# A change to a kernel

A Trainium2 kernel in raw Bass. Each change is traced through the code before it is run; then its result is given, and at the end why.

## The inputs

From the reference program:

~~~python
D_MODEL = 1024
BATCH = 1
SEQ = 512
DEPTH = 2
MEM_LEN = 256
D_FF = 2816
FFN_RES = 0.5
EPS = 1e-6
MIX_W = D_MODEL
CONV_W = D_MODEL // 4
CONV_LEN = 3
HG_HEAD_DIM = 64
HG_W = 3 * D_MODEL // 8
HG_HEADS = HG_W // HG_HEAD_DIM
HG_EXP_CLIP = 80.0
RW_HEAD_DIM = 64
RW_W = MIX_W - CONV_W - HG_W
RW_HEADS = RW_W // RW_HEAD_DIM
RW_DECAY_RANK = 64
RW_A_RANK = 64
RW_G_RANK = 128
RW_PROJ = 3 * RW_W + RW_DECAY_RANK + RW_A_RANK + RW_G_RANK
RW_SPLITS = (RW_W, 2 * RW_W, 3 * RW_W, 3 * RW_W + RW_DECAY_RANK, 3 * RW_W + RW_DECAY_RANK + RW_A_RANK)
RW_DECAY_SCALE = 0.606531
RW_GN_EPS = 64e-5
CONV_PROJ = 3 * CONV_W
HG_PROJ = 4 * HG_W
IN_W = CONV_PROJ + HG_PROJ + RW_PROJ
CHUNK = 64
XA_HEADS = 4
XA_HEAD_DIM = D_MODEL // XA_HEADS
DEPTH_2 = 1
A_HEADS = 4
A_QK_DIM = 64
A_V_DIM = 2 * A_QK_DIM
B_HEADS = 4
B_HEAD_DIM = 64
DILATED_PATTERNS = ((128, 1), (512, 4), (2048, 16))
DILATED_BLK = 128
C_HEADS = 4
C_HEAD_DIM = 64
IDX_HEADS = 8
IDX_DIM = 64
TOPK_MAX = 256
def setup_inputs(seed=0):
    out = dict(first_inputs(seed))
    for name, value in second_inputs(seed + 1).items():
        if name != "x":
            out[name + "_2"] = value
    return out
def setup_inputs(seed=0):
    import zlib
    import numpy as np
    out = dict(_drawn_inputs(seed))
    spreads = {}
    factors = {'conv_b': 3.071,
     'hgrn_lb_logits': 6.726,
     'hgrn_norm': 4.168,
     'rwkv_k_k': 6.96,
     'rwkv_ln_w': 4.694,
     'xattn_norm': 8.0,
     'mem_norm': 7.561,
     'ffn2_norm': 3.686,
     'lam_q1_2': 5.905,
     'lam_k1_2': 5.002,
     'norm_mem_2': 5.256,
     'norm_memkv_2': 3.691,
     'conv_b_2': 11.724,
     'lam_q2_2': 3.824,
     'lam_k2_2': 3.001}
    for name, (base, spread) in spreads.items():
        noise = np.random.default_rng([zlib.crc32(name.encode()), seed]).standard_normal(out[name].shape)
        drawn = base * np.exp(spread * noise) if base else spread * noise
        out[name] = jnp.asarray(drawn.astype(out[name].dtype))
    for name, factor in factors.items():
        out[name] = (out[name] * factor).astype(out[name].dtype)
    return out
~~~

## The kernel

This version passes the check below. Parts that the changes do not touch are left out, as marked.

~~~python
from contextlib import ExitStack, contextmanager
import math
import numpy as np
import concourse.bass as bass
from concourse import mybir
F32 = mybir.dt.float32
F32R = mybir.dt.float32r
I32 = mybir.dt.int32
ALU = mybir.AluOpType
ACT = mybir.ActivationFunctionType
AX = mybir.AxisListType
P = 128
D = 1024
S = 512
# ... lines 15 to 19 left out
C = 64
# ... lines 21 to 33 left out
LEVELS = (1, 2, 4, 8, 16, 32)
# ... lines 35 to 64 left out
    two = lambda m: np.concatenate([m, m], 0).astype(np.float32)
# ... lines 66 to 95 left out
        first, last = min(s.num for s in sems), max(s.num for s in sems)
# ... lines 97 to 106 left out
class Core:
    def __init__(self, nc, held):
        self.nc = nc
        at = (nc.sbuf_base + 31) // 32 * 32
# ... lines 111 to 157 left out
        self.ps = held.enter_context(nc.psum_tensor("ps", [P, 8, 512], F32))
        self.loaded = [held.enter_context(nc.semaphore(f"loaded{j}")) for j in range(RING)]
        self.n_loaded = [0] * RING
        self.rows = nc.dram_tensor("bias_rows", (HEADS, REACH), F32, kind="Internal").ap()
# ... lines 162 to 164 left out
    def c(self, name):
        return self.const[:, CONST[name][0]:CONST[name][0] + CONST[name][1]]
    def v1(self, name, k):
        at = self.layer * NV1 + VEC1[name][0] + k
# ... lines 169 to 173 left out
    def load_block(self, sp, j, block):
        rows, row, width = block
# ... lines 176 to 180 left out
def rms_norm(core, src, gain, n_tok=S, dst=None, parts=None):
# ... lines 182 to 185 left out
    with stage(nc, "squared", "summed", "rooted", "inverted", "scaled", "upper", "lower") as (
# ... lines 187 to 205 left out
        def _(dve):
# ... lines 207 to 209 left out
            for k in range(KD):
                to = whole[:, k, :] if parts else dst(k)
# ... lines 212 to 217 left out
class Stream:
    def __init__(self, core, halved, parted, used):
        self.core, self.halved, self.parted, self.used = core, halved, parted, used
        self.plan, self.values = [], []
        self.slot, self.before = [], []
    def add(self, part):
# ... lines 224 to 232 left out
        core, total = self.core, len(self.plan)
# ... lines 234 to 240 left out
        core.ahead = []
# ... lines 242 to 247 left out
        core, j, width = self.core, self.slot[n], self.plan[n][2]
# ... lines 249 to 253 left out
        core, j, width = self.core, self.slot[n], self.plan[n][2]
# ... lines 255 to 259 left out
    def some(self, pe, n, tiles, x, out, ready=None, aside=None, opens=True, closes=True):
        core, j = self.core, self.slot[n]
        pe.wait_ge(self.parted, n + 1)
        for k in tiles:
# ... lines 264 to 268 left out
            hi, lo = core.w_hi[j][:, k * P:(k + 1) * P], core.w_lo[j][:, k * P:(k + 1) * P]
# ... lines 270 to 294 left out
        self.core, self.sems = core, dict(zip(names, sems))
# ... lines 296 to 300 left out
        base = self.given[name]
# ... lines 302 to 306 left out
        self.base, self.no = phase.take("squared", KD), phase.take("summed", 1)
# ... lines 308 to 311 left out
        ph, core = self.phase, self.phase.core
# ... lines 313 to 317 left out
        ph, core = self.phase, self.phase.core
# ... lines 319 to 328 left out
        ph, core = self.phase, self.phase.core
# ... lines 330 to 332 left out
        ph, core = self.phase, self.phase.core
# ... lines 334 to 336 left out
        ph, core = self.phase, self.phase.core
# ... lines 338 to 347 left out
        self.columns = phase.core.small[:, 104:108]
    def scalar(self, act, k):
        super().scalar(act, k)
        ph, core = self.phase, self.phase.core
# ... lines 352 to 355 left out
        ph, core = self.phase, self.phase.core
# ... lines 357 to 365 left out
        ph, core = self.phase, self.phase.core
# ... lines 367 to 369 left out
        ph, core = self.phase, self.phase.core
# ... lines 371 to 376 left out
        ph, core = self.phase, self.phase.core
# ... lines 378 to 380 left out
        ph, core = self.phase, self.phase.core
        act.wait_ge(ph["step"], 2)
        act.activation(core.total2, core.total2, ACT.Sqrt, bias=core.eps(),
                       scale=1.0 / D).then_inc(ph["rooted2"], 1)
# ... lines 385 to 389 left out
        ph, core = self.phase, self.phase.core
# ... lines 391 to 398 left out
        ph, core = self.phase, self.phase.core
# ... lines 400 to 405 left out
        core = self.phase.core
# ... lines 407 to 424 left out
        self.phase, self.core, self.blocks, self.banks, self.norm = phase, phase.core, its_blocks, banks, norm
# ... lines 426 to 454 left out
        self.base = phase.take("mixed", self.pairs)
# ... lines 456 to 481 left out
        ph, core, p = self.phase, self.core, self.base + i // 2
        self.done(dve, i)
        ps = core.ps[:, self.bank(i), :]
# ... lines 485 to 496 left out
class ConvGated(Part):
# ... lines 498 to 500 left out
        self.base = phase.take("raw_in", self.n)
# ... lines 502 to 541 left out
    def taps(self, dve, i):
        ph, n = self.phase, self.base + i
        raw, to = self.raw[:, n % 4, :], self.conv[:, n % 4, :]
# ... lines 545 to 554 left out
        ph, core, k = self.phase, self.core, p - self.base // 2
# ... lines 556 to 559 left out
        ph, core, n = self.phase, self.core, self.base + i
# ... lines 561 to 580 left out
        self.base, self.first_banks = phase.take("added", KD), first_banks
# ... lines 582 to 598 left out
        ph, core = self.phase, self.core
# ... lines 600 to 612 left out
        self.base = phase.take(self.told, self.n)
# ... lines 614 to 631 left out
class Values(Part):
    def __init__(self, phase, its_blocks, x, tok_tiles, dst, bank_of, columns, columned, first_banks=None):
        super().__init__(phase, its_blocks, ())
        self.columns, self.columned = columns, columned
        self.x, self.tok_tiles, self.dst, self.bank_of, self.first_banks = x, tok_tiles, dst, bank_of, first_banks
        self.base = phase.take("copied", 2 * tok_tiles)
    def tensor_all(self, pe):
        ph, core = self.phase, self.core
        for n in range(self.n):
# ... lines 641 to 645 left out
            for t in range(self.tok_tiles):
                out = core.ps[:, self.bank_of(g, t), :]
                for k in range(2):
                    x_hi, x_lo = [x[:, 2 * b + k, t * P:(t + 1) * P] for x in self.x]
                    hi, lo = (a[slot][:, k * 512:(k + 1) * 512] for a in (core.w_hi, core.w_lo))
# ... lines 651 to 654 left out
    def vector_all(self, dve, beside=None):
# ... lines 656 to 667 left out
class MixIn(Project):
    slots, AHEAD, LORA = 3, 2, 3
    def __init__(self, phase, io, layer, norm, first_banks):
        core = phase.core
# ... lines 672 to 693 left out
        ph, core = self.phase, self.core
# ... lines 695 to 729 left out
        ph, core = self.phase, self.core
# ... lines 731 to 791 left out
    def vector_aside(self, dve, i, link):
        ph, core, p = self.phase, self.core, self.core.big
# ... lines 794 to 821 left out
                dve.tensor_tensor_scan(three(self.b)[:, m], core.c("runs"), three(self.t2)[:, m], 0.0, ALU.mult,
                                       ALU.add).then_inc(ph["cum"], 1)
# ... lines 824 to 846 left out
        if i in (18, 20):
# ... lines 848 to 850 left out
            for back in (1, 2):
                to = acc[:, n, back:S]
# ... lines 853 to 860 left out
class Recurrence:
    TURN_V, TURN_K, SCORES, UPDATES, INSIDE, ACROSS = 9, 10, 11, 12, 24, 25
    def __init__(self, phase, mix):
        core = phase.core
        self.phase, self.core, self.mix = phase, core, mix
# ... lines 866 to 878 left out
        at = (4 * m + c // 2) % 8 * C
        return self.core.ps[half(h), 4 + c % 2 + m // 2 * 2, at:at + C]
    def tensor(self, pe, i):
        ph, ps = self.phase, self.core.ps
# ... lines 883 to 896 left out
        if n is not None and not late:
# ... lines 898 to 905 left out
            for m, h, c in SYSTEMS:
                cols = slice(c * C, (c + 1) * C)
# ... lines 908 to 935 left out
        ph, ps = self.phase, self.core.ps
# ... lines 937 to 956 left out
    def differences(self, dve, n):
        ph, size = self.phase, LEVELS[n]
        cut = lambda a: a.rearrange("p (n s t) -> p n s t", s=2, t=size)
# ... lines 960 to 965 left out
    def form(self, dve, n):
        ph = self.phase
        cut = lambda a: a.rearrange("p (n s t) -> p n s t", s=2, t=LEVELS[n])
# ... lines 969 to 972 left out
    def pick(self, dve, n):
        ph, ps = self.phase, self.core.ps
# ... lines 975 to 980 left out
        size = LEVELS[n - 1] if n else C
# ... lines 982 to 984 left out
        for bank in range(4):
            to = later(self.att[:, bank * 384:(bank + 1) * 384])
# ... lines 987 to 989 left out
    def vector(self, dve, i, link):
# ... lines 991 to 998 left out
        row = lambda a, m: a[:, m * S:(m + 1) * S]
# ... lines 1000 to 1006 left out
        if 22 <= i < 25:
            m = i - 22
            dve.tensor_tensor_scan(row(self.state, m), row(self.falls, m), row(self.core.scr[:, 3, :], m), 0.0, ALU.mult,
                                   ALU.add).then_inc(ph["h_carried"], 1)
# ... lines 1011 to 1014 left out
class Select:
# ... lines 1016 to 1020 left out
        core = phase.core
        self.phase, self.core = phase, core
# ... lines 1023 to 1041 left out
        at = (i - self.SCORES) * self.PER_BLOCK
        return range(at, at + self.PER_BLOCK) if 0 <= at < self.n_parts else ()
    def tensor(self, pe, i):
        ph, core, ps = self.phase, self.core, self.core.ps
# ... lines 1046 to 1062 left out
        ph, ps = self.phase, self.core.ps
# ... lines 1064 to 1070 left out
    def vector(self, dve, i):
        ph, core, n_rounds = self.phase, self.core, TOPK // 8
# ... lines 1073 to 1077 left out
        for n in self.now(i):
# ... lines 1079 to 1087 left out
            else:
                dve.scalar_tensor_tensor(work, part, weight, work, ALU.mult, ALU.add).then_inc(ph["weighed_up"], 1)
        maxed, out = [[ph[f"{name}{k}"] for k in range(3)] for name in ("maxed", "out")]
        if i == self.ROUNDS:
            dve.wait_ge(ph["weighed_up"], self.n_parts)
            for k in range(1, QT):
                at = self.work[:, k - 1, k * P:(k + 1) * P]
                dve.tensor_tensor(at, at, core.c("behind"), ALU.add).then_inc(ph["hidden_behind"], 1)
        n = i - self.ROUNDS
        if 0 <= n < n_rounds:
# ... lines 1098 to 1103 left out
            for k in range(1, QT):
                row = self.work[:, k - 1, 0:(k + 1) * P]
                dve.wait_ge(maxed[k - 1], n + 1)
                dve.match_replace(row, self.best[:, k - 1, :], row, TAKEN).then_inc(out[k - 1], 1)
        if n == n_rounds - 1:
            for k in range(1, QT):
                row = self.work[:, k - 1, 0:(k + 1) * P]
                dve.wait_ge(out[k - 1], n_rounds)
                dve.tensor_scalar(row, row, -2e38, NEG, ALU.is_ge, ALU.mult).then_inc(ph["left_over"], 1)
# ... lines 1113 to 1142 left out
class Memory:
    def __init__(self, phase, dram, gain):
        self.phase, self.core, self.dram, self.gain = phase, phase.core, dram, gain
# ... lines 1146 to 1149 left out
        self.row, self.columns = self.core.big[:, 18, 0:MEM], self.core.big[:, 18, MEM:MEM + 2]
# ... lines 1151 to 1155 left out
    def vector_joins(self, dve):
        ph = self.phase
        dve.wait_ge(ph["mem_squared"], 1)
        for n, half_width in enumerate((4 * MEM, 2 * MEM, MEM)):
            if n:
                dve.wait_ge(ph["mem_joined"], n)
            dve.tensor_tensor(self.squares[:, 0:half_width], self.squares[:, 0:half_width],
                              self.squares[:, half_width:2 * half_width], ALU.add).then_inc(ph["mem_joined"], 1)
    def tensor_sum(self, pe):
        ph, ps = self.phase, self.core.ps
# ... lines 1166 to 1188 left out
class Attend:
    def __init__(self, phase, q, mk, mv, parts, n_projected, n_copied):
        self.phase, self.core, self.q, self.mk, self.mv, self.parts = phase, phase.core, q, mk, mv, parts
# ... lines 1192 to 1202 left out
        ph, ps = self.phase, self.core.ps
# ... lines 1204 to 1215 left out
        ph, ps = self.phase, self.core.ps
# ... lines 1217 to 1224 left out
        ph, ps = self.phase, self.core.ps
# ... lines 1226 to 1262 left out
        ph, ps = self.phase, self.core.ps
# ... lines 1264 to 1303 left out
        ph, ps = self.phase, self.core.ps
# ... lines 1305 to 1309 left out
    def take_turned(self, act, h, k):
        ph = self.phase
        act.wait_ge(ph["turned"], 2 * h + k + 1)
        act.activation(self.prob_t[:, h % 2, k, :], self.core.ps[:, self.turned_bank(h, k), :],
                       ACT.Copy).then_inc(ph["turned_out"], 1)
    def upper(self, act, h, d):
        ph, n = self.phase, 2 * h + d
        act.wait_ge(ph["gathered_o"], n + 1)
        act.activation(self.parts[0][:, n, :], self.core.ps[:, self.gathered_bank(h, d), :],
                       ACT.Copy).then_inc(ph["o_upper"], 1)
# ... lines 1320 to 1348 left out
class GroupNorm:
    EARLY, LATE = (0, 1, 2, 3, 4), (5, 6, 7)
    def __init__(self, phase):
        core = phase.core
        self.phase, self.core = phase, core
# ... lines 1354 to 1375 left out
    def vector_first(self, dve, m):
        if m < 3:
            dve.wait_ge(self.phase["y_meant"], m + 1)
            dve.scalar_tensor_tensor(self.y[:, m], self.core.ps[:, m, :], -1.0 / C, self.y[:, m], ALU.mult,
                                     ALU.add).then_inc(self.phase["y_centred"], 1)
# ... lines 1381 to 1383 left out
    def vector_last(self, dve):
        ph, core, y = self.phase, self.core, self.y
# ... lines 1386 to 1390 left out
        for m in range(3):
            dve.wait_ge(ph["y_scaled"], m + 1)
            dve.scalar_tensor_tensor(y[:, m], y[:, m], core.v1("ln_b", m), self.bonus[:, m], ALU.add,
                                     ALU.add).then_inc(ph["y_shifted"], 1)
# ... lines 1395 to 1400 left out
        core = phase.core
        self.phase, self.core = phase, core
# ... lines 1403 to 1443 left out
class Mixed:
    BEGUN = 4
    def __init__(self, phase, late):
        self.phase, self.core, self.late = phase, phase.core, late
        self.order = late.EARLY + late.LATE
    def upper(self, act, k):
        act.activation(self.core.xa[0][:, k, :], self.core.y[:, k, :], ACT.Copy).then_inc(self.phase["y_upper"], 1)
# ... lines 1451 to 1487 left out
    def tensor_all(self, pe, out, aside):
        st, late, ready = self.phase.stream, self.late, self.ready(pe)
        to = lambda i: self.core.ps[:, out.bank(i), :]
# ... lines 1491 to 1508 left out
        core = phase.core
# ... lines 1510 to 1512 left out
        at = phase.given["hidden"]
# ... lines 1514 to 1530 left out
class MemoryBlock:
    def __init__(self, phase, w_mixed, dram, w_q, w_k, w_v, w_o, layer, norm, gain_m, then, late):
        core, big = phase.core, phase.core.big
        self.phase, self.core = phase, core
# ... lines 1535 to 1540 left out
        self.keys = Project(phase, weights(w_k), (0, 1, 2, 3), None, lambda k: (core.mem_hi[:, k, :], core.mem_lo[:, k, :]),
                            lambda i: mk[:, i, :], MEM, source=self.memory.ready,
                            first_banks=lambda pe, i: pe.wait_ge(phase["added"], (6, 7, 8, 5)[i]), root=self.memory.row,
# ... lines 1544 to 1602 left out
def half(h):
    return slice(C * h, C * h + C)
# ... lines 1605 to 1607 left out
def by_head(ps, base, m, h, c, n=1):
    q, r = divmod(c, 2)
# ... lines 1610 to 1613 left out
        at = (4 * m + q) * 2
        last = pe.matmul(core.ps[:, bank, at:at + 2], squares[:, q * P:(q + 1) * P], core.c("pair")[:, 0:P:C],
                         start=True, stop=True)
# ... lines 1617 to 1625 left out
    at = ((h * 4 + c // 2) * 3 + m) * C
    return att[half(c % 2), at:at + C]
def chunk_updates(pe, ps, done, left, right, base):
    for m in range(3):
        for q in range(NCH // 2):
            for h, r in CORNERS:
                at = slice((2 * m + h) * C, (2 * m + h + 1) * C)
# ... lines 1633 to 1635 left out
def take_updates(act, ps, kv, taken, base):
    dst = kv.rearrange("p f (b q r) -> p b q r f", b=2, r=2)
    for bank in range(4):
        r, b = divmod(bank, 2)
        act.activation(dst[:, b, :, r, :], ps[:, base + bank, 0:384].rearrange("p (q f) -> p q f", q=2),
                       ACT.Copy).then_inc(taken, 1)
# ... lines 1642 to 1645 left out
def rwkv(core, layer):
    nc, ps, big = core.nc, core.ps, core.big
# ... lines 1648 to 1663 left out
    with stage(nc, "step", "squared", "summed", "rooted", "inverted", "spread", "rated", "bonus_sum", "shifted",
# ... lines 1665 to 1677 left out
        def _(dve):
            link = chain(dve, step)
            for m in range(3):
                dve.tensor_tensor_scan(three(cum_w)[:, m], core.c("runs"), three(log_w)[:, m], 0.0, ALU.mult,
                                       ALU.add).then_inc(cum, 1)
# ... lines 1683 to 1688 left out
            for m in range(3):
                link(dve.tensor_scalar(three(prod)[:, m], three(gate_a)[:, m], -1.0, core.v1("k_a", m), ALU.add, ALU.mult))
            link(dve.scalar_tensor_tensor(k, prod, 1.0, k, ALU.add, ALU.mult))
# ... lines 1692 to 1727 left out
        def _(pe):
# ... lines 1729 to 1757 left out
            for n, (src, _, ready, count) in enumerate(turns):
# ... lines 1759 to 1771 left out
        def _(act):
            for m in range(3):
                act.activation(o_sq[:, m, :], o[:, m, :], ACT.Square).then_inc(o_squared, 1)
            act.activation(core.y[:, 0:2, :], big[:, 0:2, :], ACT.Copy).then_inc(moved, 1)
# ... lines 1776 to 1787 left out
            for m in range(3):
                act.wait_ge(low_rank, m + 4)
                act.activation(three(g)[:, m], ps[:, 6 + m % 2, :], ACT.Copy).then_inc(opened, 1)
            for t in range(16):
                act.wait_ge(turned, t + 1)
                act.activation(turns[t // 4][1][:, t % 4, :], ps[:, TURN_BANKS[t % len(TURN_BANKS)], 0:384],
                               ACT.Copy).then_inc(turned_out, 1)
    n_t, ka, rb, rk, inv = s[2], s[3], s[4], s[5], s[7]
    inv_t = a[8]
    wide = lambda w: ps[:, :, 0:384].rearrange("p b (m w t) -> p w b m t", m=3, w=2)[:, w]
    place = lambda buf: buf.rearrange("p (b m t) -> p b m t", b=8, m=3)
    many = lambda mask, n, k=None: mask.unsqueeze(1).unsqueeze(1).to_broadcast([P, n, k or 24 // n, C])
    sizes = LEVELS[1:]
    n_merge = len(sizes)
    xs = [a[6], a[7]]
    with stage(nc, "made", "masked", "made_i", "inverse", "made_it", "inverse_t", "eyed", "blank", "made_x", "took_x",
               "made_v", "took_v", "made_tt", "took_tt", "made_k", "masked_k") as (
            block, made, masked, made_i, inverse, made_it, inverse_t, eyed, blank, made_x, took_x, made_v, took_v, made_tt,
# ... lines 1806 to 1812 stand in the diff
        col = lambda w, n12: slice(w * U3 // 2 + n12 * C, w * U3 // 2 + (n12 + 1) * C)
        n_of = lambda h, r, n12: n_t[half(r), col(h, n12)]
        x_of = lambda x, h, r, n12: x[half(r ^ h), col(r, n12)]
        inv_of = lambda h, r, n12: inv[half(r), col(h ^ r, n12)]
        inv_t_of = lambda h, r, n12: inv_t[half(r ^ h), col(h, n12)]
        both = lambda buf, g: buf.rearrange("p (r n t) -> p r n t", r=2, t=C)[:, :, groups[g][0]:groups[g][1]]
        two_banks = lambda bank, g: ps[:, bank + 2 * g:bank + 2 * g + 2, 0:(groups[g][1] - groups[g][0]) * C].rearrange(
# ... lines 1820 to 1825 stand in the diff
        def _(pe):
            def with_k(n):
                q, h = divmod(n, 2)
                bank = base(n // 2) + 3
                for m in range(3):
                    for r in range(2):
                        last = pe.matmul(ps[half(r), bank, 128 * m:128 * (m + 1)], chunks(k_hat)[half(h), m, 2 * q + r, :],
                                         ar[half(h), :, m, 2 * q + r], start=True, stop=True)
                last.then_inc(made_k, 1)
            for q in range(NCH // 2):
                for m in range(3):
                    for h, r in CORNERS:
                        c = 2 * q + r
                        last = pe.matmul(ps[half(r), 2 * q + h, 128 * m:128 * (m + 1)], chunks(b_hat)[half(h), m, c, :],
                                         ar[half(h), :, m, c], start=True, stop=True)
                last.then_inc(made, 1)
            pe.wait_ge(masked, 4)
            for n12 in range(12):
                q, m = divmod(n12, 3)
                for h, r in CORNERS:
                    bank, cols = beside(0, h ^ r, n12)
                    last = pe.matmul(ps[half(r), bank, cols], ar[half(h), 0, m, 2 * q + r], chunks(b_hat)[half(h), m, 2 * q + r, :],
# ... lines 1848 to 1850 left out
            for n12 in range(12):
                q, m = divmod(n12, 3)
                for h, r in CORNERS:
                    bank, cols = at(4 + 2 * h, n12)
                    last = pe.matmul(ps[half(r ^ h), bank, cols], chunks(b_hat)[half(h), m, 2 * q + r, :],
                                     ar[half(h), 0, m, 2 * q + r], start=True, stop=True)
            last.then_inc(made_it, 1)
            for n in range(n_merge):
                x, more, here, there = xs[n % 2], n < n_merge - 1, base(n), base(n + 1)
                for g, (lo, hi) in enumerate(groups):
                    if n:
                        pe.wait_ge(took_v, 2 * (n - 1) + g + 1)
                    else:
                        pe.wait_ge(inverse, g + 1)
                    for n12 in range(lo, hi):
                        for h, r in ((0, 0), (0, 1), (1, 0), (1, 1)):
                            bank, cols = beside(here, r, n12)
                            last = pe.matmul(ps[half(r ^ h), bank, cols], n_of(h, r, n12), inv_of(h, r, n12), start=True, stop=True)
# ... lines 1869 to 1880 stand in the diff
                                bank, cols = beside(there, h ^ r, n12)
# ... lines 1882 to 1899 stand in the diff
                                      inv_t[half(1 - r), U3 // 2 + lo * C:U3 // 2 + hi * C], start=True, stop=False)
                    for g, (lo, hi) in enumerate(groups):
                        pe.wait_ge(took_x, 2 * n + g + 1)
                        for n12 in range(lo, hi):
                            for h, r in ((0, 0), (0, 1), (1, 1), (1, 0)):
                                bank, cols = at(there + 2 * h, n12)
                                last = pe.matmul(ps[half(r), bank, cols], x_of(x, h, r, n12), inv_t_of(h, r, n12), start=(h == 0),
                                                 stop=(h == 0 or n12 == hi - 1))
                    last.then_inc(made_tt, 2)
        @block.scalar
        def _(act):
            for buf in (inv, inv_t):
                act.activation(buf.rearrange("p (n t) -> p n t", t=C),
# ... lines 1913 to 1921 stand in the diff
        def _(dve):
            def with_k(n):
                q, h = divmod(n, 2)
                dve.wait_ge(made_k, n + 1)
                for w, (buf, mask) in enumerate(((ka, "before"), (rk, "upto"))):
                    dve.tensor_tensor(place(buf)[:, 4 * h + q],
                                      ps[:, base(n // 2) + 3, 0:384].rearrange("p (m w t) -> p w m t", m=3, w=2)[:, w],
                                      core.c(mask).unsqueeze(1).to_broadcast([P, 3, C]), ALU.mult).then_inc(masked_k, 1)
            for q in range(NCH // 2):
                dve.wait_ge(made, q + 1)
                dve.tensor_tensor(pair_of(n_t, q), made_pair(0, q), many(core.c("before"), 2, 3), ALU.mult).then_inc(masked, 1)
                dve.tensor_tensor(pair_of(rb, q), made_pair(1, q), many(core.c("upto"), 2, 3), ALU.mult).then_inc(masked, 1)
            dve.wait_ge(made_i, 1)
            dve.wait_ge(eyed, 1)
            for g, (lo, hi) in enumerate(groups):
                mask = core.c("odd").bitcast(I32).unsqueeze(1).unsqueeze(1).to_broadcast([P, 2, hi - lo, C])
                dve.copy_predicated(both(inv, g), mask, two_banks(0, g)).then_inc(inverse, 1)
            dve.wait_ge(made_it, 1)
            dve.wait_ge(eyed, 2)
            for h in range(2):
                mask = core.c("lev")[:, 0:C].bitcast(I32).unsqueeze(1).to_broadcast([P, 12, C])
                dve.copy_predicated(of_head(inv_t, h).rearrange("p (n t) -> p n t", t=C), mask,
                                    row(4 + 2 * h, 0, 12).rearrange("p (n t) -> p n t", t=C)).then_inc(inverse_t, 1)
            for n, size in enumerate(sizes):
                more, here, there = n < n_merge - 1, base(n), base(n + 1)
                mask = core.c("low")[:, n * 32:(n + 1) * 32].rearrange("p (k t) -> p k t", t=size)
                if n == 1:
                    dve.wait_ge(eyed, 2)
                for g, (lo, hi) in enumerate(groups):
                    dve.wait_ge(made_x, 2 * n + g + 1)
# ... lines 1952 to 1968 stand in the diff
                    dve.tensor_tensor(to, to, columns(row(there, 0, 12), 1, size), ALU.add).then_inc(took_tt, 1)
    q1, from_v, from_state, onto_state = a[6], a[7], n_t, inv.rearrange("p (c f) -> p c f", c=NCH)
    kv = a[8].rearrange("p (c f) -> p c f", c=NCH)
    state = spare[:, 0:NCH * 384].rearrange("p (c m f) -> p c m f", c=NCH, m=3)
    y = a[5]
    head = lambda m, h: slice((2 * m + h) * C, (2 * m + h + 1) * C)
    with stage(nc, "blank", "started", "first_v", "solved", "joined", "read_out", "updated", "out_0", "taken_s", "taken_1",
               "taken_v", "scaled_w", "grown_r", "taken_kv", "state_0", "state_1", "step_0", "step_1", "crossed",
               "y_done") as (
            block, blank, started, first_v, solved, joined, read_out, updated, out_0, taken_s, taken_1, taken_v, scaled_w,
            grown_r, taken_kv, state_0, state_1, step_0, step_1, crossed, y_done):
        solved_at = lambda base, m, h, c: ps[half(c % 2), base + 2 * h + c // 4,
                                             (c // 2 % 2 * 3 + m) * C:(c // 2 % 2 * 3 + m + 1) * C]
# ... lines 1982 to 2000 left out
        def _(pe):
# ... lines 2002 to 2005 left out
            solve(0, inv_t, lambda m, h, c: token(a_n, m, h, c), started)
            solve(4, ka, lambda m, h, c: token(v_n, m, h, c), first_v)
            pe.wait_ge(taken_s, 2)
            for b in range(2):
                for h, r in CORNERS:
                    pe.matmul(ps[half(h), 2 * r + b, 0:384].rearrange("p (n t) -> p n t", t=C), core.c("eye")[half(r), :],
                              core.c("eye")[half(r), :].unsqueeze(1).to_broadcast([C, 6, C]), start=True, stop=False)
# ... lines 2013 to 2017 left out
            solve(4, inv_t, lambda m, h, c: att_of(q1, m, h, c), solved)
# ... lines 2019 to 2039 left out
            for c in range(1, NCH):
                for h, there, made in ((0, state_0, step_0), (1, state_1, step_1)):
                    pe.wait_ge(there, c)
# ... lines 2043 to 2058 left out
        def _(act):
            for dst, made, taken in ((q1, first_v, taken_1), (from_v, solved, taken_v)):
                act.wait_ge(made, 1)
                for h in range(2):
                    act.activation(of_head(dst, h), solved_of(4, h), ACT.Copy).then_inc(taken, 1)
            act.wait_ge(updated, 1)
            act.wait_ge(blank, 1)
            for h, there in ((0, state_0), (1, state_1)):
                act.activation(state[half(h), 1, :, h * C:(h + 1) * C], m3(ps[half(h), 4, 0:192]), ACT.Copy).then_inc(there, 1)
            to = kv.rearrange("p (b q r) f -> p b q r f", b=2, r=2)
            for r, b, q0, n in ((1, 0, 0, 2), (0, 0, 1, 1), (0, 1, 0, 2), (1, 1, 0, 1)):
                act.activation(to[:, b, q0:q0 + n, r, :],
                               ps[:, 4 + 2 * r + b, q0 * 192:(q0 + n) * 192].rearrange("p (q f) -> p q f", q=n),
                               ACT.Copy).then_inc(taken_kv, 1)
            act.wait_ge(out_0, 1)
            act.wait_ge(crossed, 1)
            for m in range(2):
                act.activation(apart(three(y)[:, m]), tile_out(m), ACT.Copy).then_inc(y_done, 1)
        @block.vector
        def _(dve):
# ... lines 2079 to 2082 left out
            to = onto_state.rearrange("p (b q r) f -> p b q r f", b=2, r=2)
            for r, b, q0, n in ((1, 0, 0, 2), (0, 0, 1, 1), (0, 1, 0, 2), (1, 1, 0, 1)):
                before = 4 * b + 2 * q0 + r - 1
                dve.tensor_tensor(
                    to[:, b, q0:q0 + n, r, :].rearrange("p q (m e) -> p q m e", m=3),
# ... lines 2088 to 2091 left out
            for m in range(3):
                to = ar[:, 1, m].rearrange("p (q r) t -> p r q t", r=2)
                dve.tensor_tensor(to, to, tile_out(m), ALU.add).then_inc(grown_r, 1)
# ... lines 2095 to 2099 left out
            for c in range(1, NCH - 1):
                for h, there, made in ((0, state_0, step_0), (1, state_1, step_1)):
                    dve.wait_ge(made, c)
                    dve.tensor_tensor(state[half(h), c + 1, :, h * C:(h + 1) * C], m3(kv[half(h), c, :]),
                                      m3(ps[half(h), 4 + h, 0:192]), ALU.add).then_inc(there, 1)
# ... lines 2105 to 2112 left out
def block2_attention(core):
    nc, ps, big = core.nc, core.ps, core.big
# ... lines 2115 to 2131 left out
    with stage(nc, "scored", "topped", "exped", "inverted", "shared", "turned", "turned_out", "gathered",
# ... lines 2133 to 2136 left out
        def _(pe):
# ... lines 2138 to 2155 left out
            def gather(n):
# ... lines 2157 to 2161 left out
                for k in range(i + 1):
                    cols = slice(k * P, (k + 1) * P)
                    if apart[n]:
                        for w in range(2):
                            at = (2 * A_HEADS + h + w - 4) * C
                            last = pe.matmul(ps[half(w), bank, 0:P], v_n[:, k, at:at + C], turned_sb[:, (t + w) % 4, cols],
                                             start=(k == 0), stop=(k == i))
                    else:
                        last = pe.matmul(ps[:, bank, 0:P], v_n[:, k, h * P:(h + 1) * P], turned_sb[:, t % 4, cols],
# ... lines 2171 to 2182 left out
        def _(dve):
            def turn_of(n, done):
# ... lines 2185 to 2189 left out
                if new:
# ... lines 2191 to 2196 left out
                    if h >= 8 and i:
                        dve.wait_ge(scored, 2 * (n + 1))
                        dve.tensor_tensor(kept, s, unpicked[:, i - 1, 0:width].unsqueeze(1).to_broadcast([P, 2, width]),
                                          ALU.add).then_inc(picked, 1)
# ... lines 2201 to 2203 left out
                    for w in range(2):
                        dve.wait_ge(scored, 2 * n + w + 1)
                        dve.tensor_tensor_reduce(kept[:, w], s[:, w], bias[:, h + w if apart[n] else h, (QT - 1 - i) * P:S],
                                                 -C ** -0.5, 3e38, ALU.add, ALU.min,
                                                 stats[:, n % 4, w, 0:1]).then_inc(topped, 1)
                if done is not None:
                    dve.wait_ge(inverted, done + 1)
                    if apart[done]:
                        for w, p in enumerate((first, second)):
                            dve.tensor_scalar(p, p, stats[:, done % 4, w, 2:3], None, ALU.mult).then_inc(shared, 1)
                    else:
# ... lines 2215 to 2218 left out
                        dve.scalar_tensor_tensor(first, second, stats[:, done % 4, 1, 2:3], first, ALU.mult,
                                                 ALU.add).then_inc(shared, 1)
# ... lines 2221 to 2227 left out
        def _(act):
# ... lines 2229 to 2236 left out
            def store(n):
                h, i = units[n]
                act.wait_ge(gathered, n + 1)
                to = h if h < 4 else 4 + (h - 4) // 2
                act.activation(out[:, to, i * P:(i + 1) * P], ps[:, 6 + n % 2, 0:P], ACT.Copy).then_inc(stored, 1)
            exps(0)
            exps(1)
            for n in range(len(units)):
# ... lines 2245 to 2247 left out
                for t in range(n_turns[n], n_turns[n + 1]):
                    act.wait_ge(turned, t + 1)
                    act.activation(turned_sb[:, t % 4, 0:(i + 1) * P], ps[:, 4 + t % 2, 0:(i + 1) * P],
                                   ACT.Copy).then_inc(turned_out, 1)
# ... lines 2252 to 2258 left out
    at = layer * NV1 + VEC1[name][0]
# ... lines 2260 to 2262 left out
        core = Core(nc, held)
# ... lines 2264 to 2271 left out
def setup(core, io):
# ... lines 2273 to 2275 left out
    with stage(core.nc, "const_in", "vec1_in", "vec2_in", "resid_in", "lam_in", "reach_in", "table_in", "flags_in") as (
            block, *there):
        @block.sync
        def _(sp):
            sp.dma_start(core.resid[:, :, :], io["x"]).then_inc(there[3], 16)
            sp.dma_start(core.vec2[:, :], io["vec2"]).then_inc(there[2], 16)
            sp.dma_start(core.vec1[:, :].rearrange("p (l n) -> p l n", l=L),
                         io["vec1"].rearrange("l p n -> p l n")).then_inc(there[1], 16)
            sp.dma_start(core.const[:, :], io["const"]).then_inc(there[0], 16)
            sp.dma_start(lam[0:64, 0:4], io["lam"]).then_inc(there[4], 16)
            sp.dma_start(reach_in, io["reach"]).then_inc(there[5], 16)
            sp.dma_start(table[0:32], io["rel_bias"]).then_inc(there[6], 16)
            sp.dma_start(table[32:34], io["flags"]).then_inc(there[7], 16)
            for j in range(KEPT):
                core.ahead.append(core.load_block(sp, j, (io["ffn1_in"], j, KD * P)))
            for sem in there:
# ... lines 2292 to 2295 left out
    with stage(core.nc, "step", "shifted", "exped", "prod", "summed", "weighed", "bias_made", "bias_copied") as (
# ... lines 2297 to 2340 left out
        def _(act):
            act.wait_ge(bias_made, 1)
            act.activation(bias_rows, core.ps[0:HEADS, 1:3, :].rearrange("p b x -> p (b x)")[:, 0:REACH],
                           ACT.Copy, scale=C ** 0.5).then_inc(bias_copied, 1)
# ... lines 2345 to 2349 left out
    core = phase.core
# ... lines 2351 to 2385 left out
    nc, last = core.nc, layer == L - 1
# ... lines 2387 to 2466 left out
        last = Norm(phase, v2("final2"), core.xb)
# ... lines 2468 to 2507 left out
def _layout(a):
# ... lines 2509 to 2530 left out
    cut = lambda lo, hi: w[..., lo:hi]
# ... lines 2532 to 2559 left out
~~~

## The check

Each version is built for the chip and then run in the instruction-level simulator with its race detector on. The run must end, and the outputs must be finite and agree with the reference within bounds. A version can fail by a data race, a semaphore race, a deadlock, NaN or inf, wrong values, a read of memory that it has not written, or a refusal by the build. The simulator fills memory that was never written with NaN and refuses most reads of bytes that still belong to an earlier tile.

## Change 1, to the kernel above

~~~diff
--- before.py
+++ after.py
@@ -1806,7 +1806,7 @@
             took_tt, made_k, masked_k):
         pair_of = lambda buf, q: place(buf).rearrange("p (h q) m t -> p q h m t", h=2)[:, q]
         made_pair = lambda w, q: ps[:, 2 * q:2 * q + 2, 0:384].rearrange("p h (m w t) -> p w h m t", m=3, w=2)[:, w]
-        groups, parts_t = ((0, 8), (8, 12)), ((0, 16), (16, 24))
+        groups = (0, 8), (8, 12)
         base = lambda n: 4 * (n % 2)
         at = lambda bank, n12: (bank + n12 // 8, slice(n12 % 8 * C, n12 % 8 * C + C))
         beside = lambda bank, w, n12: (bank + w + n12 // 8 * 2, slice(n12 % 8 * C, n12 % 8 * C + C))
@@ -1820,6 +1820,10 @@
             "p r (n t) -> p r n t", t=C)
         row = lambda bank, lo, hi: ps[:, bank + lo // 8:bank + (hi + 7) // 8, :].rearrange("p b t -> p (b t)")[:, 0:(hi - lo) * C]
         of_head = lambda t, h: t[:, h * U3 // 2:(h + 1) * U3 // 2]
+        turned_at = lambda bank, h, n12: (bank + h, slice(n12 * C, (n12 + 1) * C)) if n12 < 8 else (
+            bank + 2, slice((4 * h + n12 - 8) * C, (4 * h + n12 - 7) * C))
+        turned_of = lambda bank, g: (ps[:, bank:bank + 2, :].rearrange("p r (n t) -> p r n t", t=C) if g == 0 else
+                                     ps[:, bank + 2, :].rearrange("p (r n t) -> p r n t", r=2, t=C))
         cut = lambda a, side, size: a.rearrange("p r n (k s t) -> p r n k s t", s=2, t=size)[:, :, :, :, side]
         columns = lambda t, side, size: t.rearrange("p (k s t) -> p k s t", s=2, t=size)[:, :, side]
         @block.tensor
@@ -1869,12 +1873,24 @@
                     last.then_inc(made_x, 1)
                 pe.wait_ge(blank, n + 1)
                 if n:
-                    pe.wait_ge(took_tt, 2 * n)
-                    pe.wait_ge(masked_k, 4 * n)
+                    with_k(2 * n - 2)
+                    for lo, hi in groups:
+                        for n12 in range(lo, hi):
+                            for h, r in ((0, 0), (0, 1), (1, 0), (1, 1)):
+                                bank, cols = turned_at(there, h, n12)
+                                last = pe.matmul(ps[half(r ^ h), bank, cols], inv_of(h, r, n12), core.c("eye")[half(r), :],
+                                                 start=True, stop=True)
+                        last.then_inc(made_tt, 1)
+                    pe.wait_ge(masked_k, 4 * n - 2)
+                    with_k(2 * n - 1)
                 else:
                     pe.wait_ge(inverse_t, 2)
                 if more:
                     for g, (lo, hi) in enumerate(groups):
+                        if n:
+                            pe.wait_ge(took_tt, 2 * (n - 1) + g + 1)
+                            if g:
+                                pe.wait_ge(masked_k, 4 * n)
                         pe.wait_ge(took_x, 2 * n + g + 1)
                         for n12 in range(lo, hi):
                             for h, r in ((0, 0), (0, 1), (1, 1), (1, 0)):
@@ -1882,18 +1898,9 @@
                                 last = pe.matmul(ps[half(r), bank, cols], inv_t_of(h, r, n12), x_of(x, h, r, n12), start=True,
                                                  stop=True)
                         last.then_inc(made_v, 1)
-                    with_k(2 * n)
-                    for lo, hi in parts_t:
-                        for n24 in range(lo, hi):
-                            h, n12 = divmod(n24, 12)
-                            bank, cols = at(here, n24)
-                            for r in range(2):
-                                last = pe.matmul(ps[half(r ^ h), bank, cols], x_of(x, h, r, n12), inv_t_of(h, r, n12), start=True,
-                                                 stop=True)
-                        last.then_inc(made_tt, 1)
-                    pe.wait_ge(masked_k, 4 * n + 2)
-                    with_k(2 * n + 1)
                 else:
+                    pe.wait_ge(took_tt, 2 * n)
+                    pe.wait_ge(masked_k, 4 * n)
                     for r in range(2):
                         for j, (lo, hi) in enumerate(groups):
                             pe.matmul(ps[half(r), there + 2 + j, 0:(hi - lo) * C], core.c("eye")[half(1 - r), :],
@@ -1913,9 +1920,17 @@
                                core.c("eye").unsqueeze(1).to_broadcast([P, U3 // C, C]), ACT.Copy).then_inc(eyed, 1)
             for n, size in enumerate(sizes):
                 if n >= 2:
-                    act.wait_ge(made_tt, 2 * (n - 1))
+                    for g in range(2):
+                        act.wait_ge(made_tt, 2 * (n - 2) + g + 1)
+                        act.activation(cut(both(inv_t, g), 1, sizes[n - 2]), cut(turned_of(base(n), g), 1, sizes[n - 2]),
+                                       ACT.Copy).then_inc(took_tt, 1)
+                    act.wait_ge(made_v, 2 * (n - 1))
                 zeros = core.c("eye")[:, 0:1].unsqueeze(1).to_broadcast([P, U3 // 2 // size, size])
                 act.activation(columns(xs[n % 2], 1, size), zeros, ACT.Copy, scale=0.0).then_inc(blank, 1)
+            for g in range(2):
+                act.wait_ge(made_tt, 2 * (n_merge - 2) + g + 1)
+                act.activation(cut(both(inv_t, g), 1, sizes[-2]), cut(turned_of(base(n_merge), g), 1, sizes[-2]),
+                               ACT.Copy).then_inc(took_tt, 1)
             act.wait_ge(made_tt, 2 * n_merge)
             act.activation(of_head(inv_t, 1), row(base(n_merge) + 2, 0, 12), ACT.Copy).then_inc(took_tt, 1)
         @block.vector
@@ -1952,17 +1967,14 @@
                     dve.tensor_tensor(cut(both(xs[n % 2], g), 0, size), cut(two_banks(here, g), 0, size),
                                       mask.unsqueeze(1).unsqueeze(1).to_broadcast([P, 2, hi - lo, 32 // size, size]),
                                       ALU.mult).then_inc(took_x, 1)
+                if n:
+                    with_k(2 * n - 2)
+                    with_k(2 * n - 1)
                 if more:
                     for g in range(2):
                         dve.wait_ge(made_v, 2 * n + g + 1)
                         to = cut(both(inv, g), 0, size)
                         dve.tensor_tensor(to, to, cut(two_banks(there, g), 0, size), ALU.add).then_inc(took_v, 1)
-                    with_k(2 * n)
-                    for g, (lo, hi) in enumerate(parts_t):
-                        dve.wait_ge(made_tt, 2 * n + g + 1)
-                        to = columns(inv_t[:, lo * C:hi * C], 1, size)
-                        dve.tensor_tensor(to, to, columns(row(here, lo, hi), 1, size), ALU.add).then_inc(took_tt, 1)
-                    with_k(2 * n + 1)
                 else:
                     dve.wait_ge(made_tt, 2 * n_merge)
                     to = columns(of_head(inv_t, 0), 1, size)
~~~

### Trace

1. Hunks in order.
- Line 1806: `parts_t` removed; `groups = (0, 8), (8, 12)` kept.
- Line 1820: adds `turned_at` (PSUM place) and `turned_of` (view). n12 < 8 goes to bank+h. n12 8..11 of both h goes to bank+2, columns (4h+n12-8)*64.
- PE, 1869: for n ≥ 1, `with_k(2n-2)`, a transpose of `inv` through `eye` (`made_tt`), `with_k(2n-1)`. The v loop gains `took_tt` and `masked_k` waits.
- PE, 1882: the old `x_of`·`inv_t_of` transposed products and both `with_k` calls leave; the last merge gets the two waits.
- ACT, 1913: copies the turned blocks into `inv_t` (`took_tt`); `blank` now waits on `made_v`.
- DVE, 1952: both `with_k` move behind `took_x` of n ≥ 1; the `inv_t` add leaves.

2. Constants. `LEVELS[1:]` gives sizes 2, 4, 8, 16, 32, so n_merge = 5 and n = 0..4. U3//2 = 768 = 12*64. `base(n)` is 0, 4, 0, 4, 0, and `base(5)` = 4.

3. Are the `made_tt` counts consistent? PE raises 2 at each of n = 1..4, so 8, then `last.then_inc(made_tt, 2)` gives 10. ACT at n = 2 waits 1, 2; at n = 4 it waits 5, 6; after the loop it waits 2*3+g+1 = 7, 8. The ends wait `2 * n_merge` = 10. Consistent.

4. `took_tt`: ACT raises 2 at n = 2, 3, 4 and 2 after the loop, so 8. PE waits 1, 2 at n = 1, 5, 6 at n = 3, and `2 * n` = 8 at n = 4. The last DVE and ACT increments come after `made_tt` 10, which PE reaches only past 8. No wait on it is met by mixed increments in the printed lines.

5. `masked_k`: `with_k` calls are numbers 0..7, two increments each. At n the earlier total is 4n-4. `4 * n - 2` means the first of the pair was read out, `4 * n` both; n = 4 gives 16. DVE calls them in the same order, so `made_k` matches.

6. Can a cycle form? PE at n = 1: x, `blank` 2 (ACT raises it without waits), with_k(0), turn, then `masked_k` 2. DVE does `took_x` 3, 4 on `made_x`, then with_k(0). ACT at n = 2 waits `made_tt` 1, 2, already issued by then, and `made_v` 2 from n = 0. PE at n = 2 needs `blank` 3, which needs only those. At n = 4, `blank` 5 needs `made_tt` 6 and `made_v` 6, both from PE n ≤ 3. No cycle.

7. Does the change of the waits before `blank` expose `xs`? `xs[n % 2]` was last read by v of n-2. That ends at `made_v` = 2(n-1), exactly `act.wait_ge(made_v, 2 * (n - 1))`. The other old reader, the transposed product, is removed. The DVE half is ordered by `made_x`. Closed.

8. Is the transposed value right? `inv_of(h, r)` is `inv[half(r), col(h ^ r)]`; the output lies at `half(r ^ h)`, column block h, where `inv_t_of(h, r)` reads. Against `eye[half(r), :]` it gives the block's transpose. PE has waited both `took_v` of n-1 during x. ACT at its loop n reads `base(n)`, which is `there` of PE's n-1, with `sizes[n - 2]`, the merge just added. The old code changed only side-1 columns of `inv_t`; side 1 is copied. Shapes are [P,2,8,k,t] and [P,2,4,k,t] on both sides, and each folds to at most three free steps. Values agree.

9. Is `inv_t` ordered between PE and ACT? v of n = 0 reads it before `made_tt` 1 in PE order, and TensorE matmuls complete in program order. v of n = 1 group g waits `2 * (n - 1) + g + 1`. The DVE `inverse_t` write precedes through `pe.wait_ge(inverse_t, 2)`. Closed.

10. PSUM between engines, n = 1 (there = 0): banks 0..3 were last read by `took_x` of n = 0, and PE awaited `took_x` 2 in that v loop. with_k uses bank 3; turned blocks use 0, 1, 2. v group 0 enters banks 0, 1 after `took_tt` 1; group 1 enters 2, 3 after `took_tt` 2 and `masked_k` 4. At n = 4 banks 4..7 are freed by `took_tt` 8 and `masked_k` 16. No cross-engine collision.

11. What of TensorE against itself? Contraction is 64 rows, so `half(r)` of the operands picks the row tile; the output half picks the column tile. The Trainium skill's PSUM page says different row tiles may not write one bank together, and that two such writes into one bank × quadrant were measured to raise the collision. Group 0: bank+0 has row tile 0 in half 0 and row tile 1 in half 1; bank+1 has row tile 0 in half 1 and row tile 1 in half 0. Each bank × half always gets the same row tile. Clean by quadrant.

12. Group 1, n12 = 8, n = 1, all in bank 2:
- (0,0): rows half 0, output half 0, columns 0..63.
- (0,1): rows half 1, output half 1, columns 0..63.
- (1,0): rows half 0, output half 1, columns 256..319.
- (1,1): rows half 1, output half 0, columns 256..319.
So (0,1) and (1,0), adjacent in the queue, write bank 2, half 1, from row tiles 1 and 0. Then (1,1) and the next n12's (0,0) do so in half 0. Different columns do not help, since the collision goes by bank and quadrant.

13. Does anything order the pair? Only `last.then_inc(made_tt, 1)` after the loop; no wait stands inside it. Queue order gives ordered starts and ends, but the TensorE page describes matmuls of different row tiles as concurrent, starting about 4 ns apart. So nothing printed separates them.

14. Do neighbouring loops mix row tiles so? x: bank here+r, rows `half(r)`, one row tile per bank. v: bank there+(h^r), rows `half(r ^ h)`, likewise. The removed product had rows and output both `half(r ^ h)`. The last merge uses `eye` at `half(1 - r)` into output half r of there+2, matching the h = 1 products' row tile 1-r there. One `with_k` has a single row half h, and the two are separated by `masked_k`. Group 1's packing of both h into `bank + 2` is the only printed place in this stage where two row tiles meet in one bank × half unseparated.

15. Weighing: counts, values, `inv_t` and `xs` lifetimes and cross-engine banks close. The fault is in step 12, on every trip n = 1..4, first at n = 1. Sums are untouched, as each is one start/stop matmul, so the forecast is a PSUM bank conflict between unordered TensorE writes. The doubt left is whether the detector models row tiles.

Verdict before the run: it fails with a data race (chance of passing: 27 in 100).

### Result

The version failed with a data race.

~~~text
PsumBankConflict: PSUM bank conflict (core 0): PE WRITE(ps) and the earlier PE WRITE(ps) both use PSUM bank 2, partitions 64-95, and nothing orders them: the earlier instruction is PE instruction #3243 and engine PE is only synchronized with PE instructions through #3155. PSUM collision: two Tensor Engine matmuls from different row tiles (stationary operands at SBUF partitions 64 and 0, tiling mode 64x64) write the same PSUM bank quadrant (partitions 64-127 and 64-127) without ordering. The PE array runs different row tiles of one tiling mode concurrently; on trn2 this is NRT error 1004 (PSUM_COLLISION) at 4 or more fp32 columns per matmul and silently wrong sums at 1-2 columns.
Prior Instruction I-5290 :  PE Matmult out=[dt.float32@ps_set+263168:[[4096, 64], [1, 64]]] in=[dt.float32@const_77_set+117120:[[1824, 64], [1, 64]], dt.float32@scr_68_set+896768:[[13824, 64], [1, 64]]] start_tensor_calc=True stop_tensor_calc=True tile_size=(64, 64) tile_position=(64, 64) 
Current Instruction I-5291 :  PE Matmult out=[dt.float32@ps_set+263424:[[4096, 64], [1, 64]]] in=[dt.float32@const_77_set+384:[[1824, 64], [1, 64]], dt.float32@scr_68_set+12032:[[13824, 64], [1, 64]]] start_tensor_calc=True stop_tensor_calc=True tile_size=(64, 64) tile_position=(0, 64) 
~~~

## Trying a fix

Step 12 found it: I-5290 is (0,1), stationary at partition 64, bank 2 column 0; I-5291 is (1,0), stationary at 0, column 256. Both write partitions 64-127. Group 1's two heads need a completion wait between them, which the masked_k wait after with_k(2 * n - 2) can supply.

~~~diff
--- before.py
+++ after.py
@@ -1874,13 +1874,16 @@
                 pe.wait_ge(blank, n + 1)
                 if n:
-                    with_k(2 * n - 2)
-                    for lo, hi in groups:
+                    for heads, (lo, hi) in (((0, 1), groups[0]), ((0,), groups[1]), ((1,), groups[1])):
+                        if heads == (1,):
+                            with_k(2 * n - 2)
+                            pe.wait_ge(masked_k, 4 * n - 2)
                         for n12 in range(lo, hi):
-                            for h, r in ((0, 0), (0, 1), (1, 0), (1, 1)):
-                                bank, cols = turned_at(there, h, n12)
-                                last = pe.matmul(ps[half(r ^ h), bank, cols], inv_of(h, r, n12), core.c("eye")[half(r), :],
-                                                 start=True, stop=True)
-                        last.then_inc(made_tt, 1)
-                    pe.wait_ge(masked_k, 4 * n - 2)
+                            for h in heads:
+                                for r in range(2):
+                                    bank, cols = turned_at(there, h, n12)
+                                    last = pe.matmul(ps[half(r ^ h), bank, cols], inv_of(h, r, n12), core.c("eye")[half(r), :],
+                                                     start=True, stop=True)
+                        if heads != (0,):
+                            last.then_inc(made_tt, 1)
                     with_k(2 * n - 1)
                 else:
~~~

Head 0 of group 1 precedes with_k(2 * n - 2); made_k, the vector reads and masked_k at 4 * n - 2 prove it complete before head 1 enters bank + 2. Each half then holds one row tile at a time. All totals stay, and the vector engine reaches with_k without needing made_tt, so no cycle arises. The risks are a later hidden conflict and a detector that does not carry completion through the other engine. Chance of passing: 86 in 100.

The patched version passed the check.

The run confirms that the reordered lines build, pass the detector and give right values; the patched version was not run on a chip. The patch cures the fault: head 1 of group 1 now follows a completion wait. It gives up an overlap, since that head's matmuls wait until the vector engine has taken `with_k(2 * n - 2)`. The packing into `bank + 2` stays, and no other printed place needs mending.

## Why change 1 failed

The deciding rule is in the message and on the Trainium skill's PSUM page: two different row tiles of one tiling mode may not write one bank quadrant unordered.

A chip would be harmed: each write is 64 fp32 columns, and the page measured error 1004 from 4 columns up. Not run on a chip.

In the kernel before the change, the removed product took operands and output both at `half(r ^ h)`, so each half had one row tile.

The trace in hindsight. Steps 12 and 13 decided it, and both hold: the first names the reported pair, the second finds no wait inside the loop.

The counts recomputed agree, and the patched version keeps them: `made_tt` 10, `took_tt` 8 before the last merge, `masked_k` 16, and bases 0, 4, 0, 4, 0.

The result settles the doubt left in step 15: the detector does model row tiles, and different columns of a quadrant do not excuse the pair. The failing run stopped there; the patched version ran through the later trips and showed no second fault.

To carry over. When a change moves the PSUM outputs of matmuls that contract over 64 or 32 rows, list for each bank and 32-partition quadrant the start partitions of the stationary operands that write it. If two different row tiles of one tiling mode appear with neither a wait on the completion of the earlier one nor an explicit drain before the later one, disjoint columns do not help.
